# A change to a kernel

A Trainium2 kernel in Tile. Each change is traced through the code before it is run; then its result is given, and at the end why.

## The reference

~~~python
import numpy as np
def setup_inputs():
    B, S, D = 8, 8192, 512
    return {
        "x": np.random.randn(B, S, D).astype(np.float32),
        "lengths": np.random.randint(16, S, size=(B,)).astype(np.int64),
        "w": np.random.randn(D, D).astype(np.float32),
    }
def reference(x, lengths, w):
    B, S, D = x.shape
    pos = np.arange(S)[None, :, None]
    mask = (pos < lengths[:, None, None]).astype(np.float32)
    masked = x * mask
    cs = np.cumsum(masked, axis=1)
    midpoints = (lengths // 2).clip(0)
    b_idx = np.arange(B)
    mid_features = cs[b_idx, midpoints, :]
    return np.matmul(mid_features[:, None, :], w).squeeze(1).astype(np.float32)
import numpy as _np_drawn
_drawn = setup_inputs
def setup_inputs():
    _np_drawn.random.seed(118111574)
    return _drawn()
~~~

## The kernel

This version passes the check below.

~~~python
from contextlib import ExitStack
import concourse.bass as bass
import concourse.tile as tile
from concourse import mybir
from concourse._compat import with_exitstack
F32 = mybir.dt.float32
I32 = mybir.dt.int32
ALU = mybir.AluOpType
AX = mybir.AxisListType
P = 128
@with_exitstack
def kernel_body(
    ctx: ExitStack,
    tc: tile.TileContext,
    x: bass.AP,
    lengths: bass.AP,
    w: bass.AP,
    out: bass.AP,
):
    nc = tc.nc
    ctx.enter_context(nc.allow_non_contiguous_dma(reason="lengths"))
    ctx.enter_context(nc.allow_low_precision(reason="whole numbers below 2**24"))
    B, S, D = x.shape
    U = 4
    KC = D // P
    R = 8
    UB = S // U
    HEAD = 256
    HU = HEAD // U
    PAIRS = B // 2
    C = -(-B * (S // 2 // U + 1 - HU) // P)
    FAR = 1 << 17
    xu = x.rearrange("b (q u) d -> (b q) (u d)", u=U)
    lens_words = lengths.tensor.reshape([B]).bitcast(I32).ap().rearrange("(o t) -> o t", o=1)
    ctx.enter_context(tc.tile_critical(no_gpsimd_drain=True))
    def sb(name, shape, dt=F32):
        return ctx.enter_context(nc.sbuf_tensor(name, shape, dt))
    def ps(name, shape):
        return ctx.enter_context(nc.psum_tensor(name, shape, F32))
    def sem(name):
        return tc.alloc_semaphore(name)
    xf = sb("xf", [P, PAIRS, U * D])
    xb = sb("xb", [P, D])
    xt = sb("xt", [P, R, U * D])
    xz = sb("xz", [P, U * D])
    wt = sb("wt", [P, KC, D])
    lens = sb("lens", [1, 2 * B], I32)
    l8 = sb("l8", [1, B], I32)
    l2 = sb("l2", [1, B], I32)
    k_f = sb("k_f", [1, B])
    qe = sb("qe", [1, B])
    up_i = sb("up_i", [1, 1], I32)
    count = sb("count", [1, 1], I32)
    pad = sb("pad", [1, 1])
    row = sb("row", [1, 4 * B])
    ones = sb("ones", [1, P])
    zero = sb("zero", [1, D])
    p_i = sb("p_i", [P, 1], I32)
    p4 = sb("p4", [P, 1], I32)
    base = sb("base", [P, 1], I32)
    rank4 = sb("rank4", [P, 1])
    rank = sb("rank", [P, 1])
    q_i = sb("q_i", [P, C], I32)
    v_i = sb("v_i", [P, C * U], I32)
    f_i = sb("f_i", [P, U], I32)
    f_m = sb("f_m", [P, U], I32)
    q = sb("q", [P, C])
    v4 = sb("v4", [P, C * U])
    z = sb("z", [P, C, B + 1])
    ge = sb("ge", [P, C, B])
    idx = sb("idx", [P, C], I32)
    early = sb("early", [P, C, U, B])
    wc = sb("wc", [P, C, U, B])
    wf = sb("wf", [P, PAIRS * (U * B + 2)])
    wb = sb("wb", [P, B])
    fold_i = sb("fold_i", [P, B], I32)
    fold_m = sb("fold_m", [P, B], I32)
    fold = sb("fold", [P, B, 4])
    s_sb = sb("s_sb", [P, D])
    mf_sb = sb("mf_sb", [P, KC, 4 * B])
    o_sb = sb("o_sb", [P, P])
    s_ps = ps("s_ps", [P, D])
    mf_ps = [ps(f"mf_ps{k}", [P, D]) for k in range(KC)]
    o_ps = ps("o_ps", [P, D])
    bc_ps = ps("bc_ps", [P, D])
    s_full = [sem(f"full{c}") for c in range(C)]
    s_front = [sem(f"front{k}") for k in range(PAIRS)]
    s_back = sem("back")
    s_w = [sem(f"w{k}") for k in range(2)]
    s_len, s_out, s_pool, s_dve, s_pe, s_free, s_zero = (
        sem(n) for n in ("len", "out", "pool", "dve", "pe", "free", "zero"))
    END = "gather_end"
    LAST = slice(D - P, D)
    QUARTERS = [slice(k, D - P, KC - 1) for k in range(KC - 1)] + [LAST]
    def sync(sp):
        for b in range(B):
            skip = P if b == B - 1 else 0
            at = 64 * (b % 2)
            sp.dma_start(out=xf[at + skip // U:at + HU, b // 2],
                         in_=x[b, skip:HEAD].rearrange("(q u) d -> q (u d)", u=U),
                         ).then_inc(s_front[b // 2], 16)
        store(sp, 0)
        sp.wait_ge(s_out, 32)
    def scalar(act):
        act.dma_start(out=lens[:], in_=lens_words).then_inc(s_len, 16)
        act.memzero(xz[:])
        act.memzero(xf[64:64 + P // U, PAIRS - 1]).then_inc(s_zero, 1)
        store(act, 2)
    def store(eng, j):
        eng.wait_ge(s_dve, marks["out"])
        eng.dma_start(
            out=out.rearrange("b (j n) -> j b n", n=P)[j:j + 2],
            in_=o_sb[32 * j:32 * j + 64:4]).then_inc(s_out, 16)
    def enter(eng, name, count):
        def node(lo, hi, label):
            with nc.body(label, valid_engines=[eng.engine]):
                mid = (lo + hi) // 2
                eng.br_cmp(count, mid, target(mid + 1, hi), target(lo, mid), "IS_GT")
            for a, e in ((mid + 1, hi), (lo, mid)):
                if a < e:
                    node(a, e, target(a, e))
        def target(lo, hi):
            if lo == hi:
                return f"{name}_c{lo - 1}" if lo else f"{name}_tail"
            return f"{name}_n{lo}_{hi}"
        eng.br(target(0, C))
        node(0, C, target(0, C))
    def gpsimd(pool):
        for k in range(4):
            pool.iota(base[32 * k:32 * k + 32], pattern=[[0, 1]],
                      base=64 * (k % 2) + 8 * (k // 2) + 63 * 8 * k,
                      channel_multiplier=16).then_inc(s_pool, 1)
        pool.wait_ge(s_pool, 4)
        pool.iota(p_i[:], pattern=[[0, 1]], base=0, channel_multiplier=1)
        pool.iota(q_i[:], pattern=[[P, C]], base=0, channel_multiplier=0).then_inc(s_pool, 1)
        pool.iota(f_i[:], pattern=[[1, U]], base=0, channel_multiplier=U)
        pool.iota(fold_i[:], pattern=[[-1, B]], base=128, channel_multiplier=1)
        pool.iota(v_i[:], pattern=[[P * U, C], [1, U]], base=HEAD, channel_multiplier=0,
                  ).then_inc(s_pool, 1)
        pool.sem_inc(s_free, R)
        def gather(to, c):
            pool.indirect_dma_start(
                out=to, out_offset=None, in_=xu,
                in_offset=bass.IndirectOffsetOnAxis(ap=idx[:, c:c + 1], axis=0),
                bounds_check=B * UB - 1, oob_is_err=False,
            ).then_inc(s_full[c], 16)
        n = pool.alloc_register("n_pool")
        pool.wait_ge(s_dve, marks["count"])
        pool.load(n, count[:])
        pool.wait_ge(s_zero, 1)
        enter(pool, "gp", n)
        for c in range(C - 1, -1, -1):
            with nc.body(f"gp_c{c}", valid_engines=[pool.engine]):
                pool.wait_ge(s_dve, marks["idx"])
                if c:
                    pool.sem_inc(s_free, -1)._wait_ge(s_free, 1)
                    gather(xt[:, c % R], c)
                    pool.br(f"gp_c{c - 1}")
                else:
                    gather(xz[:], c)
                    pool.br("gp_tail")
        with nc.body("gp_tail", valid_engines=[pool.engine]):
            pool.dma_start(out=xb[:], in_=x[B - 1, :P]).then_inc(s_back, 16)
            pool.dma_start(out=wt[:, :KC - 1],
                           in_=w[:D - P].rearrange("(p k) d -> p k d", k=KC - 1)).then_inc(s_w[0], 16)
            pool.dma_start(out=wt[:, KC - 1], in_=w[LAST]).then_inc(s_w[1], 16)
            pool.drain()
            pool.br(END)
    marks = {}
    done = [0]
    def vector(dve):
        def step(do, *args, **kw):
            if done[0]:
                dve.wait_ge(s_dve, done[0])
            do(*args, **kw).then_inc(s_dve, 1)
            done[0] += 1
        def mark(name):
            marks[name] = done[0]
        tt = dve.tensor_tensor
        ts = dve.tensor_scalar
        stt = dve.scalar_tensor_tensor
        step(dve.memset, zero[:], 0.0)
        step(dve.memset, ones[:], 1.0)
        mark("ones")
        dve.wait_ge(s_pool, 5)
        step(ts, out=p4[:], in0=p_i[:], scalar1=2, scalar2=None, op0=ALU.logical_shift_right)
        step(stt, out=rank[:], in0=p4[:], scalar=-63.0, in1=base[:], op0=ALU.mult, op1=ALU.add)
        step(ts, out=q[:], in0=q_i[:], scalar1=rank[:], scalar2=None, op0=ALU.add)
        step(ts, out=z[:, :, B], in0=q[:], scalar1=float(FAR), scalar2=None, op0=ALU.add)
        dve.wait_ge(s_len, 16)
        step(ts, out=l8[:], in0=lens[:, ::2], scalar1=3, scalar2=None, op0=ALU.logical_shift_right)
        step(ts, out=k_f[:], in0=l8[:], scalar1=float(1 - HU), scalar2=0.0, op0=ALU.add, op1=ALU.max)
        step(dve.tensor_tensor_scan, out=qe[:], data0=k_f[:], data1=zero[:, :B], initial=0.0,
             op0=ALU.add, op1=ALU.add)
        step(ts, out=up_i[:], in0=qe[:, B - 1:], scalar1=float(P - 1), scalar2=None, op0=ALU.add)
        step(ts, out=count[:], in0=up_i[:], scalar1=7, scalar2=None, op0=ALU.logical_shift_right)
        mark("count")
        step(stt, out=pad[:], in0=count[:], scalar=float(P), in1=qe[:, B - 1:], op0=ALU.mult,
             op1=ALU.subtract)
        step(stt, out=row[:, :B], in0=qe[:], scalar=pad[:], in1=k_f[:], op0=ALU.add,
             op1=ALU.subtract)
        step(ts, out=row[:, B:B + 1], in0=pad[:], scalar1=-1.0, scalar2=float(HU - FAR),
             op0=ALU.mult, op1=ALU.add)
        step(ts, out=row[:, B + 1:2 * B], in0=k_f[:, :B - 1], scalar1=-1.0, scalar2=float(UB),
             op0=ALU.mult, op1=ALU.add)
        step(ts, out=l2[:], in0=lens[:, ::2], scalar1=1, scalar2=None, op0=ALU.logical_shift_right)
        step(stt, out=row[:, 2 * B:3 * B], in0=l2[:], scalar=1.0, in1=lens[:, ::2], op0=ALU.add,
             op1=ALU.min)
        step(stt, out=row[:, 3 * B:], in0=row[:, :B], scalar=float(U), in1=row[:, 2 * B:3 * B],
             op0=ALU.mult, op1=ALU.add)
        mark("row")
        dve.wait_ge(s_pe, 1)
        starts, jumps, rows, ends = (bc_ps[:, k * B:(k + 1) * B] for k in range(4))
        step(tt, out=ge[:], in0=q[:].unsqueeze(2).to_broadcast((P, C, B)),
             in1=starts.unsqueeze(1).to_broadcast((P, C, B)), op=ALU.is_ge)
        step(tt, out=z[:, :, :B], in0=ge[:], in1=jumps.unsqueeze(1).to_broadcast((P, C, B)),
             op=ALU.mult)
        step(dve.tensor_reduce, out=idx[:], in_=z[:], axis=AX.X, op=ALU.add)
        mark("idx")
        step(dve.memset, wf[:], 0.0)
        step(dve.memset, wb[:], 0.0)
        dve.wait_ge(s_pool, 6)
        step(ts, out=f_m[:], in0=f_i[:], scalar1=HEAD - 1, scalar2=None, op0=ALU.bitwise_and)
        diag = wf[:].rearrange("p (f e) -> p f e", f=PAIRS)
        for h in range(2):
            at = slice(64 * h, 64 * h + 64)
            step(tt, out=diag[at, :, h:h + U * B:B],
                 in0=f_m[at].unsqueeze(1).to_broadcast((64, PAIRS, U)),
                 in1=rows[at, h::2].unsqueeze(2).to_broadcast((64, PAIRS, U)), op=ALU.is_lt)
        mark("front")
        step(ts, out=rank4[:], in0=rank[:], scalar1=float(U), scalar2=None, op0=ALU.mult)
        step(ts, out=v4[:], in0=v_i[:], scalar1=rank4[:], scalar2=None, op0=ALU.add)
        step(tt, out=early[:].rearrange("p c u b -> p (c u) b"),
             in0=v4[:].unsqueeze(2).to_broadcast((P, C * U, B)),
             in1=ends.unsqueeze(1).to_broadcast((P, C * U, B)), op=ALU.is_lt)
        step(tt, out=wc[:], in0=early[:], in1=ge[:].unsqueeze(2).to_broadcast((P, C, U, B)),
             op=ALU.mult)
        step(ts, out=fold_m[:], in0=fold_i[:], scalar1=31, scalar2=None, op0=ALU.bitwise_and)
        step(tt, out=wb[:, B - 1:], in0=p_i[:], in1=rows[:, B - 1:], op=ALU.is_lt)
        step(dve.memset, fold[:], 0.0)
        step(ts, out=fold[:, :, 0], in0=fold_m[:], scalar1=0, scalar2=None, op0=ALU.is_equal)
        mark("w")
        dve.wait_ge(s_pe, 2)
        for k in range(KC):
            step(dve.tensor_copy, out=s_sb[:, k * P:(k + 1) * P], in_=s_ps[:, QUARTERS[k]])
        mark("s")
        for k in range(KC):
            dve.wait_ge(s_pe, 3 + k)
            step(dve.tensor_copy, out=mf_sb[:, k], in_=mf_ps[k][:, :4 * B])
        mark("mf")
        dve.wait_ge(s_pe, 3 + KC)
        step(dve.tensor_copy, out=o_sb[:], in_=o_ps[:, :P])
        mark("out")
    def tensor(pe):
        def add(j, weights, rows, cols=slice(0, D)):
            return pe.matmul(s_ps[32 * j:32 * j + B, cols], lhsT=weights, rhs=rows,
                             start=False, stop=False, skip_group_check=True,
                             tile_position=(0, 32 * j))
        n = pe.alloc_register("n_pe")
        pe.wait_ge(s_dve, marks["ones"])
        for to, width in ((s_ps, D), (o_ps, P)):
            for j in range(4):
                pe.matmul(to[32 * j:32 * j + 32, :width], lhsT=zero[:, :32], rhs=zero[:, :width],
                          start=True, stop=False, skip_group_check=True, tile_position=(0, 32 * j))
        pe.wait_ge(s_dve, marks["row"])
        pe.matmul(bc_ps[:, :4 * B], lhsT=ones[:], rhs=row[:], start=True, stop=True,
                  ).then_inc(s_pe, 1)
        pe.load(n, count[:])
        pe.wait_ge(s_dve, marks["front"])
        for f in range(PAIRS):
            pe.wait_ge(s_front[f], 32)
            if f == PAIRS - 1:
                pe.wait_ge(s_zero, 1)
            for u in range(U):
                at = (f * U + u) * B
                add(u, wf[:, at:at + B], xf[:, f, u * D:(u + 1) * D])
        pe.wait_ge(s_dve, marks["w"])
        enter(pe, "pe", n)
        for c in range(C - 1, -1, -1):
            with nc.body(f"pe_c{c}", valid_engines=[pe.engine]):
                pe.wait_ge(s_full[c], 16)
                rows = xt[:, c % R] if c else xz[:]
                for u in range(U):
                    mm = add(u, wc[:, c, u], rows[:, u * D:(u + 1) * D])
                if c:
                    mm.then_inc(s_free, 1)
                pe.br(f"pe_c{c - 1}" if c else "pe_tail")
        with nc.body("pe_tail", valid_engines=[pe.engine]):
            pe.wait_ge(s_back, 16)
            for j in range(4):
                mm = add(j, wb[:], xb[:, j * P:(j + 1) * P], slice(j * P, (j + 1) * P))
            mm.then_inc(s_pe, 1)
            for k in range(KC):
                pe.wait_ge(s_dve, marks["s"] - KC + k + 1)
                pe.matmul(mf_ps[k][:, :4 * B], lhsT=s_sb[:, k * P:(k + 1) * P],
                          rhs=fold[:].rearrange("p b r -> p (b r)"),
                          start=True, stop=True).then_inc(s_pe, 1)
            for k in range(KC):
                pe.wait_ge(s_dve, marks["mf"] - KC + k + 1)
                if k in (0, KC - 1):
                    pe.wait_ge(s_w[k // (KC - 1)], 16)
                for j in range(4):
                    mm = pe.matmul(o_ps[32 * j:32 * j + 32, :P], lhsT=mf_sb[:, k],
                                   rhs=wt[:, k, j * P:(j + 1) * P], start=False,
                                   stop=(k == KC - 1), skip_group_check=True,
                                   tile_position=(0, 32 * j))
            mm.then_inc(s_pe, 1)
            pe.br(END)
    programs = [(nc.vector, vector, "dv"), (nc.sync, sync, "sy"), (nc.scalar, scalar, "ac"),
                (nc.gpsimd, gpsimd, "gp"), (nc.tensor, tensor, "pe")]
    for eng, _, name in programs:
        eng.br(f"{name}_0")
    for eng, program, name in programs:
        with nc.body(f"{name}_0", valid_engines=[eng.engine]):
            program(eng)
            if name not in ("gp", "pe"):
                eng.br(END)
    nc.switch_bb(END)
_INS = ['x', 'lengths', 'w']
_OUTS = [((8, 512), 'float32')]
def kernel(**inputs):
    import numpy as _np
    import concourse.bacc as _bacc
    import concourse.tile as _tile
    from concourse import mybir as _mybir
    from concourse.bass_utils import run_bass_kernel_spmd as _run
    nc = _bacc.Bacc("TRN2", target_bir_lowering=False, num_devices=1)
    arrays, args = {}, []
    for name in _INS:
        a = _np.ascontiguousarray(inputs[name])
        if a.dtype.kind in "iu":
            a = a.astype(_np.int64)
        arrays[f"in_{name}_dram"] = a
        args.append(nc.dram_tensor(f"in_{name}_dram", a.shape, _mybir.dt.from_np(a.dtype), kind="ExternalInput").ap())
    for i, (shape, dtype) in enumerate(_OUTS):
        dt = _mybir.dt.from_np(_np.dtype(dtype))
        args.append(nc.dram_tensor(f"out_{i}_dram", shape, dt, kind="ExternalOutput").ap())
    with _tile.TileContext(nc) as tc:
        kernel_body(tc, *args)
    r = _run(nc, [arrays], core_ids=[0])
    got = tuple(r.results[0][f"out_{i}_dram"] for i in range(len(_OUTS)))
    return got[0]
~~~

## The check

Each version is built for the chip and then run in the instruction-level simulator with its race detector on. The run must end, and the outputs must be finite and agree with the reference within bounds. A version can fail by a data race, a semaphore race, a deadlock, NaN or inf, wrong values, a read of memory that it has not written, or a refusal by the build. The simulator fills memory that was never written with NaN and refuses most reads of bytes that still belong to an earlier tile. Tile gives a tile its slot at its first write; tiles of one tag take their slots in the order in which the code first writes them, while other ready work may be reordered; a deadlock over slots is found when the kernel is built.

## Change 1, to the kernel above

~~~diff
--- before.py
+++ after.py
@@ -62,8 +62,11 @@
     rank = sb("rank", [P, 1])
     q_i = sb("q_i", [P, C], I32)
     v_i = sb("v_i", [P, C * U], I32)
-    f_i = sb("f_i", [P, U], I32)
-    f_m = sb("f_m", [P, U], I32)
+    u_i = sb("u_i", [P, U], I32)
+    half = sb("half", [P, 1], I32)
+    odd = sb("odd", [P, 1], I32)
+    out_of = sb("out_of", [P, 1])
+    first = sb("first", [P, 2])
     q = sb("q", [P, C])
     v4 = sb("v4", [P, C * U])
     z = sb("z", [P, C, B + 1])
@@ -80,31 +83,35 @@
     mf_sb = sb("mf_sb", [P, KC, 4 * B])
     o_sb = sb("o_sb", [P, P])
     s_ps = ps("s_ps", [P, D])
-    mf_ps = [ps(f"mf_ps{k}", [P, D]) for k in range(KC)]
+    mf_ps = ps("mf_ps", [P, KC, 4 * B])
     o_ps = ps("o_ps", [P, D])
     bc_ps = ps("bc_ps", [P, D])
     s_full = [sem(f"full{c}") for c in range(C)]
     s_front = [sem(f"front{k}") for k in range(PAIRS)]
     s_back = sem("back")
-    s_w = [sem(f"w{k}") for k in range(2)]
+    s_w = [sem(f"w{k}") for k in range(3)]
     s_len, s_out, s_pool, s_dve, s_pe, s_free, s_zero = (
         sem(n) for n in ("len", "out", "pool", "dve", "pe", "free", "zero"))
     END = "gather_end"
-    LAST = slice(D - P, D)
-    QUARTERS = [slice(k, D - P, KC - 1) for k in range(KC - 1)] + [LAST]
+    FIRST_HALF, LAST_HALF = slice(0, D // 2), slice(D // 2, D)
+    QUARTERS = [slice(0, D // 2, 2), slice(1, D // 2, 2), slice(2 * P, 3 * P), slice(3 * P, D)]
+    W_AT = (0, 2, 3)
     def sync(sp):
-        for b in range(B):
-            skip = P if b == B - 1 else 0
-            at = 64 * (b % 2)
-            sp.dma_start(out=xf[at + skip // U:at + HU, b // 2],
+        for f in range(PAIRS - 1):
+            sp.dma_start(out=xf[:, f],
+                         in_=x[2 * f:2 * f + 2, :HEAD].rearrange("b (q u) d -> q b (u d)", u=U),
+                         ).then_inc(s_front[f], 16)
+        sp.wait_ge(s_zero, 1)
+        for b, skip in ((B - 2, 0), (B - 1, P)):
+            sp.dma_start(out=xf[2 * skip // U + b % 2::2, PAIRS - 1],
                          in_=x[b, skip:HEAD].rearrange("(q u) d -> q (u d)", u=U),
-                         ).then_inc(s_front[b // 2], 16)
+                         ).then_inc(s_front[PAIRS - 1], 16)
         store(sp, 0)
         sp.wait_ge(s_out, 32)
     def scalar(act):
         act.dma_start(out=lens[:], in_=lens_words).then_inc(s_len, 16)
-        act.memzero(xz[:])
-        act.memzero(xf[64:64 + P // U, PAIRS - 1]).then_inc(s_zero, 1)
+        act.memzero(xf[:2 * P // U, PAIRS - 1]).then_inc(s_zero, 1)
+        act.memzero(xz[:]).then_inc(s_zero, 1)
         store(act, 2)
     def store(eng, j):
         eng.wait_ge(s_dve, marks["out"])
@@ -133,7 +140,7 @@
         pool.wait_ge(s_pool, 4)
         pool.iota(p_i[:], pattern=[[0, 1]], base=0, channel_multiplier=1)
         pool.iota(q_i[:], pattern=[[P, C]], base=0, channel_multiplier=0).then_inc(s_pool, 1)
-        pool.iota(f_i[:], pattern=[[1, U]], base=0, channel_multiplier=U)
+        pool.iota(u_i[:], pattern=[[1, U]], base=0, channel_multiplier=0)
         pool.iota(fold_i[:], pattern=[[-1, B]], base=128, channel_multiplier=1)
         pool.iota(v_i[:], pattern=[[P * U, C], [1, U]], base=HEAD, channel_multiplier=0,
                   ).then_inc(s_pool, 1)
@@ -147,7 +154,7 @@
         n = pool.alloc_register("n_pool")
         pool.wait_ge(s_dve, marks["count"])
         pool.load(n, count[:])
-        pool.wait_ge(s_zero, 1)
+        pool.wait_ge(s_zero, 2)
         enter(pool, "gp", n)
         for c in range(C - 1, -1, -1):
             with nc.body(f"gp_c{c}", valid_engines=[pool.engine]):
@@ -161,9 +168,10 @@
                     pool.br("gp_tail")
         with nc.body("gp_tail", valid_engines=[pool.engine]):
             pool.dma_start(out=xb[:], in_=x[B - 1, :P]).then_inc(s_back, 16)
-            pool.dma_start(out=wt[:, :KC - 1],
-                           in_=w[:D - P].rearrange("(p k) d -> p k d", k=KC - 1)).then_inc(s_w[0], 16)
-            pool.dma_start(out=wt[:, KC - 1], in_=w[LAST]).then_inc(s_w[1], 16)
+            pool.dma_start(out=wt[:, :2], in_=w[FIRST_HALF].rearrange("(p k) d -> p k d", k=2),
+                           ).then_inc(s_w[0], 16)
+            for k in (2, 3):
+                pool.dma_start(out=wt[:, k], in_=w[QUARTERS[k]]).then_inc(s_w[k - 1], 16)
             pool.drain()
             pool.br(END)
     marks = {}
@@ -220,13 +228,21 @@
         step(dve.memset, wf[:], 0.0)
         step(dve.memset, wb[:], 0.0)
         dve.wait_ge(s_pool, 6)
-        step(ts, out=f_m[:], in0=f_i[:], scalar1=HEAD - 1, scalar2=None, op0=ALU.bitwise_and)
+        step(ts, out=half[:], in0=p_i[:], scalar1=1, scalar2=None, op0=ALU.logical_shift_right)
+        step(ts, out=odd[:], in0=p_i[:], scalar1=1, scalar2=None, op0=ALU.bitwise_and)
+        step(ts, out=out_of[:], in0=odd[:], scalar1=float(-FAR), scalar2=float(FAR), op0=ALU.mult,
+             op1=ALU.add)
+        step(stt, out=first[:, 1:], in0=half[:], scalar=float(U), in1=out_of[:], op0=ALU.mult,
+             op1=ALU.add)
+        step(ts, out=out_of[:], in0=odd[:], scalar1=float(FAR), scalar2=None, op0=ALU.mult)
+        step(stt, out=first[:, :1], in0=half[:], scalar=float(U), in1=out_of[:], op0=ALU.mult,
+             op1=ALU.add)
         diag = wf[:].rearrange("p (f e) -> p f e", f=PAIRS)
         for h in range(2):
-            at = slice(64 * h, 64 * h + 64)
-            step(tt, out=diag[at, :, h:h + U * B:B],
-                 in0=f_m[at].unsqueeze(1).to_broadcast((64, PAIRS, U)),
-                 in1=rows[at, h::2].unsqueeze(2).to_broadcast((64, PAIRS, U)), op=ALU.is_lt)
+            step(stt, out=diag[:, :, h:h + U * B:B],
+                 in0=u_i[:].unsqueeze(1).to_broadcast((P, PAIRS, U)), scalar=first[:, h:h + 1],
+                 in1=rows[:, h::2].unsqueeze(2).to_broadcast((P, PAIRS, U)),
+                 op0=ALU.add, op1=ALU.is_lt)
         mark("front")
         step(ts, out=rank4[:], in0=rank[:], scalar1=float(U), scalar2=None, op0=ALU.mult)
         step(ts, out=v4[:], in0=v_i[:], scalar1=rank4[:], scalar2=None, op0=ALU.add)
@@ -241,14 +257,13 @@
         step(ts, out=fold[:, :, 0], in0=fold_m[:], scalar1=0, scalar2=None, op0=ALU.is_equal)
         mark("w")
         dve.wait_ge(s_pe, 2)
-        for k in range(KC):
-            step(dve.tensor_copy, out=s_sb[:, k * P:(k + 1) * P], in_=s_ps[:, QUARTERS[k]])
+        for half_of in (FIRST_HALF, LAST_HALF):
+            step(dve.tensor_copy, out=s_sb[:, half_of], in_=s_ps[:, half_of])
         mark("s")
-        for k in range(KC):
-            dve.wait_ge(s_pe, 3 + k)
-            step(dve.tensor_copy, out=mf_sb[:, k], in_=mf_ps[k][:, :4 * B])
+        dve.wait_ge(s_pe, 3)
+        step(dve.tensor_copy, out=mf_sb[:], in_=mf_ps[:])
         mark("mf")
-        dve.wait_ge(s_pe, 3 + KC)
+        dve.wait_ge(s_pe, 4)
         step(dve.tensor_copy, out=o_sb[:], in_=o_ps[:, :P])
         mark("out")
     def tensor(pe):
@@ -268,9 +283,7 @@
         pe.load(n, count[:])
         pe.wait_ge(s_dve, marks["front"])
         for f in range(PAIRS):
-            pe.wait_ge(s_front[f], 32)
-            if f == PAIRS - 1:
-                pe.wait_ge(s_zero, 1)
+            pe.wait_ge(s_front[f], 32 if f == PAIRS - 1 else 16)
             for u in range(U):
                 at = (f * U + u) * B
                 add(u, wf[:, at:at + B], xf[:, f, u * D:(u + 1) * D])
@@ -290,15 +303,16 @@
             for j in range(4):
                 mm = add(j, wb[:], xb[:, j * P:(j + 1) * P], slice(j * P, (j + 1) * P))
             mm.then_inc(s_pe, 1)
+            for k, at in enumerate(QUARTERS):
+                if k in (0, 2):
+                    pe.wait_ge(s_dve, marks["s"] - 1 + k // 2)
+                mm = pe.matmul(mf_ps[:, k], lhsT=s_sb[:, at], rhs=fold[:].rearrange(
+                    "p b r -> p (b r)"), start=True, stop=True, skip_group_check=True)
+            mm.then_inc(s_pe, 1)
+            pe.wait_ge(s_dve, marks["mf"])
             for k in range(KC):
-                pe.wait_ge(s_dve, marks["s"] - KC + k + 1)
-                pe.matmul(mf_ps[k][:, :4 * B], lhsT=s_sb[:, k * P:(k + 1) * P],
-                          rhs=fold[:].rearrange("p b r -> p (b r)"),
-                          start=True, stop=True).then_inc(s_pe, 1)
-            for k in range(KC):
-                pe.wait_ge(s_dve, marks["mf"] - KC + k + 1)
-                if k in (0, KC - 1):
-                    pe.wait_ge(s_w[k // (KC - 1)], 16)
+                if k in W_AT:
+                    pe.wait_ge(s_w[W_AT.index(k)], 16)
                 for j in range(4):
                     mm = pe.matmul(o_ps[32 * j:32 * j + 32, :P], lhsT=mf_sb[:, k],
                                    rhs=wt[:, k, j * P:(j + 1) * P], start=False,
~~~

### Trace

1. Hunks in order.
   - Buffers: `f_i`, `f_m` go; `u_i`, `half`, `odd`, `out_of`, `first` come.
   - PSUM: `mf_ps` becomes one [P, 4, 32] tensor.
   - `s_w` has 3 semaphores; `QUARTERS` is redefined, `W_AT` is new.
   - `sync`: one DMA per pair for pairs 0..2, interleaved by partition parity; the last pair has two stepped DMAs behind `s_zero`.
   - `scalar`: the two memzeros swap, each with an increment.
   - `gpsimd`: iota `u_i`, wait `s_zero` 2, three `wt` loads.
   - `vector`: front weights from `first`; two `s_sb` copies, one `mf_sb` copy; waits on `s_pe` at 3 and 4.
   - `tensor`: `s_front` at 16 or 32, four `mf_ps` matmuls with one increment, `W_AT` waits.

2. Does the pair DMA put rows where the weights expect them? The source `"b (q u) d -> q b (u d)"` has shape [64, 2, 2048] and the target `xf[:, f]` is [128, 2048]. Both hold 262144 elements; walked in order, partition 2q+b gets batch 2f+b, rows 4q..4q+3. A shape difference of this kind also stands in the passing `store`, where [2, 8, 128] in DRAM meets [16, 128] in SBUF, so the builder takes it. The SBUF side keeps partitions in dim 0, as the Trainium skill's "DMA: Bandwidth & Descriptors" asks; the extra dimension is on the DRAM side.

3. Last pair. For b=6: skip 0, target `xf[0::2, 3]`, 64 partitions, source 256/4 = 64 rows. For b=7: skip 128, start 2*128//4 + 1 = 65, partitions 65, 67, ..., 127, which is 32; the source has 128/4 = 32 rows, q = 32..63, and 2q+1 begins at 65. Partitions 1, 3, ..., 63 get only the memzero of `xf[:64, 3]`. Every partition of the slot is therefore written.

4. Can the memzero land after the DMA of b=6? `sp.wait_ge(s_zero, 1)` precedes both DMAs. ACT issues the `xf` memzero first and the `xz` memzero second, on a strict FIFO, so value 1 means the `xf` one is done. PE dropped its own `s_zero` wait, but it waits `s_front[3]` at 32, raised by DMAs issued behind the `sp` wait. The order is carried transitively. Pool's 2 covers `xz` before a gather into it.

5. Do the b=6 and b=7 DMAs race? Both are in flight, at even and odd partitions: disjoint bytes, although their partition spans 0..126 and 65..127 overlap. They share `s_front[3]`, but the wait is for the full 32, which needs both. Only a detector that compares bounding spans would object; the printed lines show no common byte.

6. Front weights. `half` = p>>1, `odd` = p&1. `out_of` is FAR for even p and 0 for odd p, giving `first[:, 1]` = 4q + out_of; then it is rewritten as 0 even, FAR odd, for `first[:, 0]`. Each `step` waits for the preceding one, so the rewrite is safe. For p=0, h=0: u+0 < rows[2f]; p=1, h=0: u+131072 is never below; p=127, h=1: 252+u < rows[2f+1]. This matches the layout of step 2. Values stay far below 2^24.

7. Where do these land? A `diag` row is 34 wide, so entry f*34 + h + 8u minus the lhsT start 32f + 8u is column 2f+h. That is the batch. For f=0, 1, 3 and h=1: columns 1, 3, 7. The other columns hold the `wf` memset.

8. Operand legality of the new `stt`: `in0` is `u_i` in SBUF, `in1` is `rows` in PSUM, the scalar is a [P, 1] fp32 in SBUF. One PSUM tensor input, as the PSUM page permits. All start at partition 0, and shapes are [128, 4, 4]. `u_i` is produced before the `v_i` iota whose increment makes `s_pool` 6, and DVE waits 6. `p_i` is covered by the earlier wait for 5.

9. For b=7 rows 0..127, the front weights may be 1 over zeros at odd partitions 1..63; `xb` with `wb` adds those rows in the tail. No row is counted twice.

10. `mf_ps` has 4*32*4 = 512 bytes. Four `start=True` matmuls write columns 0..31, 32..63, 64..95, 96..127. Does a later start destroy an earlier result? The PSUM page says bits are cleared and data kept; each group is one matmul, so nothing accumulates. All four sit in one bank.

11. If PSUM tensors are packed without bank padding, `o_ps` begins in the same bank as `mf_ps`. The starts then clear the bits of the zeroed `o_ps`, and its k=0 matmul overwrites instead of adding to zero: the same value, and k=1..3 add. `bc_ps[:, :32]` would start at byte 4608, wholly inside bank 2. DVE's read of `mf_ps` and PE's `o_ps` writes are split by `pe.wait_ge(s_dve, marks["mf"])`, so no collision arises under either packing.

12. `s_sb` copies are two steps. For k=0 PE waits `marks["s"] - 1`, the first half; for k=2 `marks["s"]`. k=1 reads columns 1, 3, ..., 255 of the first half. k=0,1 matmuls may run beside the second copy, which reads `s_ps` in another bank.

13. Feature order: k=0 partition p is feature 2p, k=1 is 2p+1; `wt[:, :2]` holds `w[2p+k]`. k=2 and 3 are 256+p and 384+p, and load `w[QUARTERS[k]]`. Waits: k=0 on `s_w[0]`, k=2 on `s_w[1]`, k=3 on `s_w[2]`; the loads increment `s_w[k-1]`. They match.

14. `s_pe`: 1 for `bc_ps`, 2 tail, 3 last `mf_ps` matmul, 4 last `o_ps` matmul. DVE waits 2, 3, 4. The TensorE page says matmuls complete in program order, so one increment on the last covers four. No leftover use of `LAST`, `f_i`, `f_m` or `mf_ps[k]` as a list remains. SBUF growth is a few bytes.

15. Weighing: no fault was met. The riskiest new access is the pair of interleaved stepped DMAs over a slot partly zeroed by ACT, closed by `sp.wait_ge(s_zero, 1)` and the wait for 32. Residual doubts are the span view of step 5 and a builder check on the strided operands. The forecast is a pass.

Verdict before the run: it passes the check (chance of passing: 86 in 100).

### Result

The version passed the check.

## Why change 1 passed

A near version failed with a data race:

~~~text
PsumBankConflict: PSUM bank conflict (core 0): DVE READ(s_ps) and the earlier Activation READ(s_ps) both use PSUM bank 0, partitions 0-31, and nothing orders them: the earlier instruction is Activation instruction #4 and engine DVE is only synchronized with Activation instructions through #3.
Prior Instruction I-167 : ACT TensorCopy wait:S[pe]>=2 out=[dt.float32@s_sb_set+256:[[512, 128], [1, 256]]] in=[dt.float32@s_ps_set+256:[[512, 128], [1, 256]]]  update:S[act]++1
Current Instruction I-145 : DVE TensorCopy wait:S[dve]>=39 out=[dt.float32@s_sb_set:[[512, 128], [1, 256]]] in=[dt.float32@s_ps_set:[[512, 128], [1, 256]]]  update:S[dve]++1
~~~

From that version to this one:

~~~diff
--- before.py
+++ after.py
@@ -91,6 +91,6 @@
     s_back = sem("back")
     s_w = [sem(f"w{k}") for k in range(3)]
-    s_len, s_out, s_pool, s_dve, s_pe, s_act, s_free, s_zero = (
-        sem(n) for n in ("len", "out", "pool", "dve", "pe", "act", "free", "zero"))
+    s_len, s_out, s_pool, s_dve, s_pe, s_free, s_zero = (
+        sem(n) for n in ("len", "out", "pool", "dve", "pe", "free", "zero"))
     END = "gather_end"
     FIRST_HALF, LAST_HALF = slice(0, D // 2), slice(D // 2, D)
@@ -113,6 +113,4 @@
         act.memzero(xf[:2 * P // U, PAIRS - 1]).then_inc(s_zero, 1)
         act.memzero(xz[:]).then_inc(s_zero, 1)
-        act.wait_ge(s_pe, 2)
-        act.copy(out=s_sb[:, 2 * P:], in_=s_ps[:, LAST_HALF]).then_inc(s_act, 1)
         store(act, 2)
     def store(eng, j):
@@ -260,5 +258,6 @@
         mark("w")
         dve.wait_ge(s_pe, 2)
-        step(dve.tensor_copy, out=s_sb[:, :2 * P], in_=s_ps[:, FIRST_HALF])
+        for half_of in (FIRST_HALF, LAST_HALF):
+            step(dve.tensor_copy, out=s_sb[:, half_of], in_=s_ps[:, half_of])
         mark("s")
         dve.wait_ge(s_pe, 3)
@@ -306,8 +305,6 @@
             mm.then_inc(s_pe, 1)
             for k, at in enumerate(QUARTERS):
-                if k == 0:
-                    pe.wait_ge(s_dve, marks["s"])
-                if k == 2:
-                    pe.wait_ge(s_act, 1)
+                if k in (0, 2):
+                    pe.wait_ge(s_dve, marks["s"] - 1 + k // 2)
                 mm = pe.matmul(mf_ps[:, k], lhsT=s_sb[:, at], rhs=fold[:].rearrange(
                     "p b r -> p (b r)"), start=True, stop=True, skip_group_check=True)
~~~

The place where this could most easily break is the evacuation of `s_ps`. Its 512 fp32 columns fill one bank, so `FIRST_HALF` and `LAST_HALF` share that bank in every quadrant.

The near version split the halves between engines: `act.copy(out=s_sb[:, 2 * P:], in_=s_ps[:, LAST_HALF])` on ScalarE and a `dve.tensor_copy` of `FIRST_HALF` on VectorE. Both were released by `s_pe` at 2, and nothing ordered one against the other. The message names that pair: I-167, reading from `s_ps_set+256`, and I-145, in "PSUM bank 0, partitions 0-31".

The deciding rule is in the message and in the Trainium skill's PSUM page: two engines on one bank and quadrant collide, read against read included, even at disjoint columns.

Here `for half_of in (FIRST_HALF, LAST_HALF):` puts both copies on VectorE. `step` makes the second wait on `s_dve` for the first, and no ScalarE instruction touches PSUM. PE is past its last write to `s_ps` once `s_pe` reaches 2. It reads the halves of `s_sb` after `marks["s"] - 1 + k // 2`, which is the first copy for k=0 and the second for k=2. The overlapping PE writes go to `mf_ps`, which starts in a different bank from `s_ps`.

The trace in hindsight. Step 12 comes nearest to the decisive point: it traces the two `s_sb` copies and shows PE writing another bank meanwhile. It does not ask whether a second engine reads the bank of `s_ps`, nor say that keeping both halves on VectorE is what avoids the collision, so the trace closes that risk only in part. The access it ranked riskiest, the interleaved DMAs of steps 3 to 5, was sound. The pass settles two doubts for the simulator: step 5's bounding spans and the builder check on strided operands in step 15. Step 11 argued both packings without knowing which one the builder uses; the pass does not tell which. Behaviour on a chip: not run.

To carry over. When a PSUM evacuation is cut into column halves, check whether both halves lie in one bank and which engine reads each: two engines with no order between them collide even on disjoint columns and even when both only read.
